# A change to a kernel

A Trainium2 kernel in raw Bass. Each change is traced through the code before it is run; then its result is given, and at the end why.

## The inputs

From the reference program:

~~~python
D_MODEL = 1024
BATCH = 1
SEQ = 256
DEPTH = 2
N_EVEN = (DEPTH + 1) // 2
N_ODD = DEPTH // 2
EPS = 1e-6
ATTN_WIDTH = D_MODEL // 2
CONV_WIDTH = D_MODEL // 2
DA_HEADS = 4
DA_HEAD_DIM = ATTN_WIDTH // (2 * DA_HEADS)
DA_V_DIM = 2 * DA_HEAD_DIM
Q_BLOCK = 128
CONV_KERNEL = 31
CONV_GROUPS = 8
AB_IN_WIDTH = 3 * ATTN_WIDTH + 2 * CONV_WIDTH
HGRN_HEADS = 8
HGRN_KDIM = D_MODEL // HGRN_HEADS
HGRN_VDIM = D_MODEL // HGRN_HEADS
HGRN_CHUNK = 32
HGRN_IN_WIDTH = 4 * D_MODEL
FFN_DENSE = 2816
N_EXPERTS = 8
TOP_K = 2
FFN_EXPERT = 3584
kernel_name = 'hybrid_diffattn_conformer_hgrn2_moe'
_drawn_inputs = setup_inputs
def setup_inputs(seed: int = 0) -> dict:
    key = jax.random.key(seed)
    ks = jax.random.split(key, 22)
    def normal(k, shape, scale):
        return jax.random.normal(k, shape, jnp.float32) * scale
    def gain(k, shape):
        return 1.0 + normal(k, shape, 0.02)
    return {
        'x': normal(ks[0], (BATCH, SEQ, D_MODEL), 1.0),
        'mix_norm': gain(ks[1], (DEPTH, D_MODEL)),
        'ffn_norm': gain(ks[2], (DEPTH, D_MODEL)),
        'ab_w_in': normal(ks[3], (N_EVEN, D_MODEL, AB_IN_WIDTH), D_MODEL ** -0.5),
        'ab_w_out': normal(ks[4], (N_EVEN, ATTN_WIDTH + CONV_WIDTH, D_MODEL), (ATTN_WIDTH + CONV_WIDTH) ** -0.5),
        'da_q_gain': gain(ks[5], (N_EVEN, DA_HEAD_DIM)),
        'da_k_gain': gain(ks[6], (N_EVEN, DA_HEAD_DIM)),
        'da_lambda': normal(ks[7], (N_EVEN, 4, DA_HEAD_DIM), 0.1),
        'da_subln': gain(ks[8], (N_EVEN, DA_V_DIM)),
        'conv_dw': normal(ks[9], (N_EVEN, CONV_KERNEL, CONV_WIDTH), CONV_KERNEL ** -0.5),
        'conv_dw_bias': normal(ks[10], (N_EVEN, CONV_WIDTH), 0.01),
        'conv_gn_gain': gain(ks[11], (N_EVEN, CONV_WIDTH)),
        'conv_gn_bias': normal(ks[12], (N_EVEN, CONV_WIDTH), 0.01),
        'hgrn_w_in': normal(ks[13], (N_ODD, D_MODEL, HGRN_IN_WIDTH), D_MODEL ** -0.5),
        'hgrn_lb_logits': normal(ks[14], (N_ODD, HGRN_HEADS * HGRN_KDIM), 0.5),
        'hgrn_norm': gain(ks[15], (N_ODD, D_MODEL)),
        'hgrn_w_out': normal(ks[16], (N_ODD, D_MODEL, D_MODEL), D_MODEL ** -0.5),
        'ffn_w_in': normal(ks[17], (N_EVEN, D_MODEL, 2 * FFN_DENSE), D_MODEL ** -0.5),
        'ffn_w_out': normal(ks[18], (N_EVEN, FFN_DENSE, D_MODEL), FFN_DENSE ** -0.5),
        'moe_router': normal(ks[19], (N_ODD, D_MODEL, N_EXPERTS), D_MODEL ** -0.5),
        'moe_w_in': normal(ks[20], (N_ODD, N_EXPERTS, D_MODEL, 2 * FFN_EXPERT), D_MODEL ** -0.5),
        'moe_w_out': normal(ks[21], (N_ODD, N_EXPERTS, FFN_EXPERT, D_MODEL), FFN_EXPERT ** -0.5),
    }
def setup_inputs(seed=0):
    import zlib
    import numpy as np
    out = dict(_drawn_inputs(seed))
    spreads = {}
    factors = {'da_k_gain': 9.224,
     'conv_dw_bias': 3.763,
     'conv_gn_gain': 13.393,
     'conv_gn_bias': 26.574,
     'hgrn_norm': 28.762,
     'da_subln': 6.353,
     'ffn_norm': 6.685}
    for name, (base, spread) in spreads.items():
        noise = np.random.default_rng([zlib.crc32(name.encode()), seed]).standard_normal(out[name].shape)
        drawn = base * np.exp(spread * noise) if base else spread * noise
        out[name] = __import__('jax').numpy.asarray(drawn.astype(out[name].dtype))
    for name, factor in factors.items():
        out[name] = (out[name] * factor).astype(out[name].dtype)
    return out
~~~

## The kernel

This version passes the check below. Parts that the changes do not touch are left out, as marked.

~~~python
import math
from contextlib import ExitStack
import concourse.bass as bass
from concourse import mybir
ALU = mybir.AluOpType
ACT = mybir.ActivationFunctionType
AX = mybir.AxisListType
F32 = mybir.dt.float32
F32R = mybir.dt.float32r
BF16 = mybir.dt.bfloat16
I8 = mybir.dt.int8
I32 = mybir.dt.int32
P = 128
T = 256
TT = T // P
D = 1024
# ... lines 17 to 20 left out
R = 6
S = 3
EPS = 1e-6
HEADS = 4
HD = 64
TAPS = 31
PE_TAPS = 15
# ... lines 28 to 33 stand in the diff
U_AB_OUT, N_OUT = 10, 4
U_FFN = 14
FFN_STEPS = 11
U_HG_IN, N_HG_IN = U_FFN + 3 * FFN_STEPS, 16
U_HG_OUT = U_HG_IN + N_HG_IN
U_MOE = U_HG_OUT + N_OUT
MC = 512
KH = KC // 2
MOE_STEPS = 7
STEP_UNITS = 6
MOE_UNITS = NE * MOE_STEPS * STEP_UNITS
# ... lines 45 to 55 left out
def build(nc, A, out):
    with ExitStack() as ctx:
        def sb(name, shape, dt=F32):
            return ctx.enter_context(nc.sbuf_tensor(name, shape, dt))
        def sem(name):
            return ctx.enter_context(nc.semaphore(name))
        bank = ctx.enter_context(nc.psum_tensor("bank", [P, 8, 512], F32))
# ... lines 63 to 67 left out
        xn = sb("xn", [P, TT, D])
        h_hl = sb("h_hl", [P, 2, KC, T], F32R)
        h_h, h_l = h_hl[:, 0, :, :], h_hl[:, 1, :, :]
        ident = sb("ident", [P, P])
        mean_all = sb("mean_all", [P, P])
        mean_64 = sb("mean_64", [P, P])
        before_b = sb("before_b", [P, P], BF16)
# ... lines 75 to 81 stand in the diff
        n_stat = sb("n_stat", [P, 4, 5, TT])
        router = sb("router", [P, KC, NE])
        flag = sb("flag", [P, 1], I32)
        warm = sb("warm", [P, 16])
        ident_h = sb("ident_h", [P, P], BF16)
        sb("spare", [P, 16])
        def phase(items):
            made = []
            with ExitStack() as inner:
                for n, shape, dt in items:
                    made.append(inner.enter_context(nc.sbuf_tensor(n, shape, dt)))
            return made
# ... lines 94 to 104 left out
        gate_f, up_f, silu_g, act_f, act_h, act_l = phase([
            ("gate_f", [P, 512], F32), ("up_f", [P, 512], F32), ("silu_g", [P, 512], F32), ("act_f", [P, 512], F32),
            ("act_h", [P, 2, 512], F32R), ("act_l", [P, 2, 512], F32R)])
        key_t, qry_t, val_n, lf_h, lf_l, att, dq, dk, decay, span, lmask, lb = phase([
            ("key_t", [P, HH, T], F32), ("qry_t", [P, HH, T], F32), ("val_n", [P, TT, D], F32),
            ("lf_h", [P, TT, D], F32R), ("lf_l", [P, TT, D], F32R), ("att", [P, HH, 3, P], F32),
# ... lines 111 to 124 stand in the diff
            return diag_a[:, n, :] if n < 16 else diag_b[:, n - 16, :]
        def qk_inv_of(i):
            return rs[:, i, :] if i < 2 else p_0[:, i - 2, :, :].rearrange("p h t -> p (h t)")
# ... lines 128 to 136 left out
        w_in = [sem(f"w_in{i}") for i in range(R)]
        w_high, w_used = sem("w_high"), sem("w_used")
        w_low = sem("w_low")
        x_in = [sem(f"x_in{tt}") for tt in range(TT)]
        par_in, lam_in, rout_in, gain_in = sem("par_in"), sem("lam_in"), sem("rout_in"), sem("gain_in")
        mix_in, mix_t, mix_cp = sem("mix_in"), sem("mix_t"), sem("mix_cp")
        half_high, half_low = sem("half_high"), sem("half_low")
        par_in_pool = sem("par_in_pool")
        par_t, par_cp = sem("par_t"), sem("par_cp")
        const, dve_const = sem("const"), sem("dve_const")
        n_sq, n_eps, n_rms, n_rs, n_xn, n_t, n_high, n_low = (
            sem(f"n_{k}") for k in "sq eps rms rs xn t high low".split())
        o_part, x_add = sem("o_part"), sem("x_add")
        lam_d, lam_e, sub_g, lb_d = sem("lam_d"), sem("lam_e"), sem("sub_g"), sem("lb_d")
        c_s, c_g, c_y, c_diag, c_pe, c_sum = (sem(k) for k in "c_s c_g c_y c_diag c_pe c_sum".split())
        qk_raw, qk_sq, qk_ms, qk_ln, qk_rs, q_n, v_cp = (sem(k) for k in "qk_raw qk_sq qk_ms qk_ln qk_rs q_n v_cp".split())
        s_sc, s_mx, s_nm, s_ex, s_rc, s_p0, s_w = (sem(k) for k in "s_sc s_mx s_nm s_ex s_rc s_p0 s_w".split())
        a_t, a_wt, a_o, a_sq, a_ms, a_ln, a_rs, a_of, a_h, a_l = (sem(f"a_{k}") for k in "t wt o sq ms ln rs of h l".split())
        g_m, g_c, g_sq, g_v, g_ln, g_rs, g_n, g_s, g_h, g_l = (sem(f"g_{k}") for k in "m c sq v ln rs n s h l".split())
        f_silu, f_mul, f_high, f_low = (sem(f"f_{k}") for k in "silu mul high low".split())
        f_gate, f_up = sem("f_gate"), sem("f_up")
        hg_ev, hg_d, hg_ln, hg_t, hg_h, hg_l, hg_gg, hg_z = (sem(f"hg_{k}") for k in "ev d ln t h l gg z".split())
        hd, hd_cp, sp_d, sp_e, sp_m, sp_k, sp_s, sp_c0, sp_c1 = (sem(k) for k in "hd hd_cp sp_d sp_e sp_m sp_k sp_s sp_c0 sp_c1".split())
        o_o, o_sq, o_ms, o_ln, o_rs, o_n, o_g, o_h, o_l = (sem(f"o_{k}") for k in "o sq ms ln rs n g h l".split())
        r_act, r_dve, r_lg, r_d, r_e, r_rank, r_flag = (sem(f"r_{k}") for k in "act dve lg d e rank flag".split())
# ... lines 162 to 167 stand in the diff
            return w.rearrange("(c p) f -> p c f", p=P)
        def out_rows(w):
            return w.rearrange("(s c p) d -> s p c d", p=P, c=OC)
        ab_in, ab_out = in_cols(A["ab_w_in"][0]), out_rows(A["ab_w_out"][0])
        ffn_in, ffn_out = in_cols(A["ffn_w_in"][0]), out_rows(A["ffn_w_out"][0])
        hg_in, hg_out = in_cols(A["hgrn_w_in"][0]), out_rows(A["hgrn_w_out"][0])
# ... lines 174 to 183 left out
        def wait_split(eng, u0, rounds=0):
            eng.wait_ge(w_low, u0 + 1 + R * rounds)
# ... lines 186 to 188 left out
            return v.rearrange("p a (b s r) -> p a b s r", s=2, r=h)[:, :, :, half, :]
        def moe_experts(r, body, fori):
            u, n0 = U_MOE + r * MOE_UNITS + 4, r * NE
# ... lines 192 to 198 stand in the diff
                    expert(e, e, 0, e % 2, e == NE - 1)
                return
            expert(0, 0, 0, 0, False)
            with fori(0, (NE - 2) // 2) as pair:
                for h in range(2):
                    expert(pair * 2 + (1 + h), 1 + h, pair * (2 * MOE_STEPS), 1 - h, False)
            expert(NE - 1, NE - 1, 0, 1, True)
        def last_scores(g):
            return g if g // 8 == 3 and g % 2 == 0 and g >= 26 else g - 1
        def load(sp, u0, view, src, rounds=0):
            if u0 >= R:
                wait_split(sp, u0 - R, rounds)
            sp.dma_start(view(raw, u0 % R), src).then_inc(w_in[u0 % R], 16)
        def split_high(act, u0, rounds=0):
            act.wait_ge(w_in[u0 % R], 16 * (u0 // R + 1) + 16 * rounds)
            if u0 >= S:
                act.wait_ge(w_used, u0 - S + 1 + R * rounds)
            act.activation(w_h[:, u0 % S, :], raw[:, u0 % R, :], ACT.Copy).then_inc(w_high, 1)
        def split_low(eng, u0, rounds=0):
            eng.wait_ge(w_high, u0 + 1 + R * rounds)
# ... lines 219 to 221 left out
        def param_rows(eng, done, *rows):
            for src, at in rows:
                v = src.rearrange("l (c p) -> (l c) p", p=P)
                eng.dma_start(par_rows[at:at + v.shape[0], :], v).then_inc(done, 16)
        @block.gpsimd
        def _(pool):
            made = [0]
            def step(ins):
                made[0] += 1
                ins.then_inc(const, 1)
                pool.wait_ge(const, made[0])
            def select(view, pattern, base, cm, op=ALU.is_ge, fill=0.0):
                step(pool.affine_select(out=view, in_=view, compare_op=op, fill=fill, base=base, pattern=pattern,
                                        channel_multiplier=cm))
# ... lines 236 to 245 left out
            with nc.allow_non_contiguous_dma(reason="small parameters, loaded once"):
                param_rows(pool, par_in_pool, (A["conv_dw_bias"], C_DWB), (A["conv_gn_gain"], C_GG), (A["conv_gn_bias"], C_GB))
                pool.dma_start(lam_rows[:], A["da_lambda"].rearrange("o a b -> o (a b)").to_broadcast([P, 4 * HD])).then_inc(lam_in, 16)
# ... lines 249 to 262 left out
            select(earlier[:], [[0, TT], [1, NE], [-1, NE]], -1, 0)
            for r in range(2):
                step(pool.iota(slot_no[:, r, :], pattern=[[1, P]], base=CAP * r + 1, channel_multiplier=0,
# ... lines 266 to 272 stand in the diff
            for c in range(2):
                for k in range(PE_TAPS):
                    col = (TAPS - PE_TAPS + k) * 4 + 2 + c
                    pool.tensor_scalar(diag(c * PE_TAPS + k), ident[:], dw[:, col:col + 1], None, ALU.mult).then_inc(c_diag, 1)
# ... lines 277 to 294 left out
            def gate_gain(heads):
                for h in heads:
                    pool.tensor_scalar(gate_t[:, h, :], gate_t[:, h, :], par[:, C_HN + h:C_HN + h + 1], None,
                                       ALU.mult).then_inc(hg_gg, 1)
# ... lines 299 to 302 left out
            for g in range(GROUPS):
# ... lines 304 to 308 left out
                for li in range(2):
                    if 2 * p + li < 7:
                        h = LEVELS[2 * p + li]
                        ins = pool.tensor_tensor(half_of(level_of(dk, g, li), h, 0), half_of(k, h, 0),
                                                 half_of(level_of(decay, g, li), h, 0), ALU.mult)
                    elif tt == 0:
                        ins = pool.tensor_tensor(level_of(dk, g, li), k, level_of(decay, g, li), ALU.mult)
                ins.then_inc(sp_k, 1)
            pool.wait_ge(hg_ev, 20)
# ... lines 318 to 323 stand in the diff
                sp.dma_start(x[:, tt, :], A["x"][0, tt * P:(tt + 1) * P, :]).then_inc(x_in[tt], 16)
            load(sp, U_AB_IN, as_in, ab_in[:, :, AB_ORDER[0]:AB_ORDER[0] + UC])
            sp.wait_ge(const, n_const["rows"])
            with nc.allow_non_contiguous_dma(reason="small parameters, loaded once"):
                sp.dma_start(dw_rows[0:TAPS * 4, :], A["conv_dw"].rearrange("o k (c p) -> (o k c) p", p=P)).then_inc(par_in, 16)
                param_rows(sp, par_in, (A["ffn_norm"], C_FFN), (A["hgrn_norm"], C_HN), (A["hgrn_lb_logits"], C_LB))
# ... lines 330 to 352 left out
            def moe_pair(u0, e, step, rounds):
                for up in range(2):
                    for half in range(2):
                        src = in_cols(w1[e])[:, half * KH:(half + 1) * KH, up * MOE_UP + step * MC:up * MOE_UP + (step + 1) * MC]
                        load(sp, u0 + 2 * up + half, as_half, src, rounds)
# ... lines 358 to 364 stand in the diff
                moe_rows(u0 if end else u0 + 4, e, j, rounds)
            def moe_round(r):
                moe_pair(U_MOE + r * MOE_UNITS, 0, 0, 0)
                moe_experts(r, moe_body, sp.Fori)
            moe_round(0)
            sp.wait_ge(r_flag, 1)
            over = sp.value_load(flag[0:1, 0:1], min_val=0, max_val=1)
            with sp.If(over > 0):
                moe_round(1)
# ... lines 374 to 380 stand in the diff
        def _(dve):
            dve.memset(eps[:], EPS).then_inc(dve_const, 1)
            def add_part(n, tt, half):
                if tt + half < 2:
                    dve.wait_ge(o_part, 3 * (n - 1) + 2 * tt + half + 1)
                else:
                    dve.wait_ge(w_used, (U_FFN, U_HG_IN, U_MOE)[n - 1])
                v = x[:, tt, half * 512:(half + 1) * 512]
                dve.tensor_tensor(v, bank[:, 4 + 2 * tt + half, :], v, ALU.add).then_inc(x_add, 1)
            def norm_eps(n, tt):
                dve.wait_ge(n_sq, 4 * n + 2 * tt + 1)
                dve.tensor_scalar(n_stat[:, n, 2, tt:tt + 1], n_stat[:, n, 0, tt:tt + 1], 1.0 / D, EPS, ALU.mult, ALU.add).then_inc(n_eps, 1)
            def norm_scale(n, tt):
# ... lines 394 to 396 left out
                for half in range(2):
                    v = slice(half * 512, (half + 1) * 512)
                    dve.tensor_scalar(xn[:, tt, v], x[:, tt, v], n_stat[:, n, 4, tt:tt + 1], None, ALU.mult).then_inc(n_xn, 1)
            def token_rows(tt):
                dve.wait_ge(gain_in, 16)
                dve.scalar_tensor_tensor(out=x_g[:, tt, :], in0=x[:, tt, :], scalar=n_stat[:, 3, 4, tt:tt + 1], in1=gain_row[:],
                                         op0=ALU.mult, op1=ALU.mult).then_inc(x_gain, 1)
            def token_rest(tt):
                dve.wait_ge(x_high, tt + 1)
                dve.tensor_tensor(x_g[:, tt, :], x_g[:, tt, :], x_b[:, 0, tt, :], ALU.subtract).then_inc(x_gain, 1)
            def token_low(tt):
                dve.wait_ge(x_mid, tt + 1)
                dve.tensor_tensor(x_b[:, 2, tt, :], x_g[:, tt, :], x_b[:, 1, tt, :], ALU.subtract).then_inc(x_low, 1)
# ... lines 410 to 422 left out
            def norm_low(n, col, parts=range(4)):
                for j in parts:
                    dve.wait_ge(n_high, 8 * n + 2 * j + 2)
                    b = j if n == 3 else 4 + j
                    for c in range(2):
                        dve.scalar_tensor_tensor(out=h_l[:, 2 * j + c, :], in0=bank[:, b, c * T:(c + 1) * T],
                                                 scalar=par[:, col + 2 * j + c:col + 2 * j + c + 1], in1=h_h[:, 2 * j + c, :],
                                                 op0=ALU.mult, op1=ALU.subtract).then_inc(n_low, 1)
# ... lines 431 to 447 left out
            dve.tensor_scalar(par[:, C_SUB:C_SUB + 1], par[:, C_SUB:C_SUB + 1], 1.0 - LAM_INIT, None, ALU.mult).then_inc(sub_g, 1)
            split_low(dve, 2)
            dve.wait_ge(lam_in, 16)
            for i in range(2):
                dve.tensor_tensor(lam_prod[:, i, :], lam_rows[:, 2 * i, :], lam_rows[:, 2 * i + 1, :], ALU.mult).then_inc(lam_d, 1)
            dve.wait_ge(lam_d, 2)
            dve.tensor_reduce(lam[:, 0:2], lam_prod[:], AX.X, ALU.add).then_inc(lam_d, 1)
            def conv_value(i):
                dve.wait_ge(c_s, i + 1)
                dve.tensor_tensor(conv_in[:, 2 * i:2 * i + 2, TAPS - 1:], bank[:, AB_BANK[2 * i], :].rearrange("p (a t) -> p a t", a=2),
                                  sig[:].rearrange("p (a t) -> p a t", a=2), ALU.mult).then_inc(c_g, 1)
            def conv_taps(i, first, end):
                if first == 0:
                    dve.wait_ge(c_g, i + 1)
                    for c in (2 * i, 2 * i + 1):
                        dve.tensor_scalar(conv_y[:, c, :], conv_in[:, c, 0:T], dw[:, c:c + 1], par[:, C_DWB + c:C_DWB + c + 1],
                                          ALU.mult, ALU.add).then_inc(c_y, 1)
                    first = 1
                with dve.Fori(first, end) as k:
                    for c in (0, 1):
                        ch = 2 * i + c
                        dve.wait_ge(c_y, k * 2 + (2 * TAPS * i + c - 1))
                        dve.scalar_tensor_tensor(out=conv_y[:, ch, :], in0=conv_in[:, ch, bass.ds(k, T)],
                                                 scalar=dw[:, bass.ds(k * 4 + ch, 1)], in1=conv_y[:, ch, :],
                                                 op0=ALU.mult, op1=ALU.add).then_inc(c_y, 1)
            def qk_norm(i):
# ... lines 474 to 476 left out
                for c in range(2) if i < 2 else (0,):
                    r = slice(HD * c, HD * (c + 1)) if i < 2 else slice(0, P)
                    dve.scalar_tensor_tensor(out=q_t[r, c, pair, :] if i < 2 else k_t[:, pair, :],
                                             in0=q_raw[r, i, :].rearrange("p (a t) -> p a t", a=2), scalar=par[r, col:col + 1],
                                             in1=qk_inv_of(i)[r, :].rearrange("p (a t) -> p a t", a=2),
                                             op0=ALU.mult, op1=ALU.mult).then_inc(q_n, 1)
# ... lines 483 to 497 left out
            dve.tensor_scalar(lam[:, 5:6], lam[:, 4:5], -LAM_INIT, None, ALU.add).then_inc(lam_d, 1)
            def row_max(b):
                n, w, idx = (4, P, 4 * b) if b < 2 else (2, T, 8 + 2 * (b - 2))
                dve.wait_ge(s_sc, b + 1)
                dve.tensor_reduce(smx[:, idx:idx + n], bank[:, 2 + b, 0:n * w].rearrange("p (n w) -> p n w", n=n),
                                  AX.X, ALU.max).then_inc(s_mx, 1)
                dve.wait_ge(s_mx, b + 1)
                dve.tensor_scalar(nmx[:, idx:idx + n], smx[:, idx:idx + n], -HD ** -0.5, None, ALU.mult).then_inc(s_nm, 1)
            def weights(qt, pr):
# ... lines 507 to 510 left out
                dve.tensor_scalar(rsum[:, 8 * qt + 4:8 * qt + 8], rsum[:, 8 * qt + 4:8 * qt + 8], lam[:, 5:6], None, ALU.mult).then_inc(s_rc, 1)
# ... lines 512 to 630 left out
            def own(q):
                tt, hq = q // 2, q % 2
                dve.wait_ge(hd, q + 1)
                dve.tensor_tensor(att[:, 4 * hq:4 * hq + 4, 2 * tt, :], bank[:, 2 + q, :].rearrange("p (h t) -> p h t", h=4),
                                  ident[:].unsqueeze(1).to_broadcast([P, 4, P]), ALU.mult).then_inc(hd_cp, 1)
# ... lines 636 to 687 left out
            for j in range(4):
                dve.wait_ge(o_rs, j + 1)
                dve.tensor_tensor(o_nrm(j), bank[:, O_BANK[j], :], o_inv(j), ALU.mult).then_inc(o_n, 1)
# ... lines 691 to 697 left out
                dve.tensor_tensor(v, v, gate_t[:, 2 * j:2 * j + 2, :], ALU.mult).then_inc(o_g, 1)
# ... lines 699 to 701 left out
            dve.memset(chosen[:], 0.0).then_inc(r_pad, 1)
            residual_norm(3)
            for k in range(ACT_CHUNKS, KC):
                dve.wait_ge(n_t, 4 * 3 + k // 2 + 1)
                dve.tensor_scalar(h_f[:, k, :], bank[:, k // 2, (k % 2) * T:(k % 2 + 1) * T], par[:, C_FFN + 8 + k:C_FFN + 9 + k], None,
                                  ALU.mult).then_inc(r_dve, 1)
            token_rest(0)
            done = [0]
            def step(ins):
                done[0] += 1
                ins.then_inc(r_d, 1)
                dve.wait_ge(r_d, done[0])
# ... lines 714 to 720 left out
            dve.tensor_tensor(above[:, 0, :, :, :], other, mine, ALU.is_gt).then_inc(r_d, 1)
# ... lines 722 to 741 left out
            def combine():
                dve.wait_ge(r_e, 1)
                step(dve.tensor_scalar(pick[:, 6, :], pick[:, 5, :], 1.0, None, ALU.add))
                step(dve.reciprocal(pick[:, 7, :], pick[:, 6, :]))
                step(dve.tensor_tensor(pick[:, 8, :], pick[:, 5, :], pick[:, 7, :], ALU.mult))
                step(dve.tensor_tensor(logit[:, 7, :, :], logit[:, 4, :, :], wide(pick[:, 7, :]), ALU.mult))
                step(dve.tensor_tensor(logit[:, 8, :, :], logit[:, 5, :, :], wide(pick[:, 8, :]), ALU.mult))
                step(dve.tensor_tensor(comb[:].rearrange("p (a e) -> p a e", a=TT)[:, :, 0:NE], logit[:, 7, :, :], logit[:, 8, :, :], ALU.add))
            def choose(e, r, b):
# ... lines 751 to 758 stand in the diff
            def gather_low(n, b):
                for i in range(2):
                    dve.wait_ge(m_hh, n * 2 + (i + 1))
                    dve.tensor_tensor(hs_l[:, b, 4 * i:4 * i + 4, :], bank[:, 5 + i, :].rearrange("p (c t) -> p c t", c=4),
                                      hs_h[:, b, 4 * i:4 * i + 4, :], ALU.subtract).then_inc(m_hl, 1)
            def moe_mul(s):
                dve.wait_ge(m_si, s + 1)
                dve.tensor_tensor(m_act[:], m_silu[:], bank[:, 1, :], ALU.mult).then_inc(m_mul, 1)
# ... lines 767 to 774 stand in the diff
                dve.wait_ge(w_used, u0 + 1 + R * rounds)
# ... lines 776 to 804 stand in the diff
                if not final:
                    split_low(dve, u0 + 8, rounds)
            turn = [0]
            def moe_round(r):
                turn[0] = r
# ... lines 810 to 816 stand in the diff
                    token_low(1)
                    dve.wait_ge(r_rank, 2)
                    step(dve.tensor_copy(logit[:, 9, :, :], bank[:, 3, 0:P].rearrange("p (a e) -> p a e", a=TT)[:, :, 0:NE]))
                    step(dve.tensor_tensor(logit[:, 10, 0, :], logit[:, 9, 0, :], logit[:, 9, 1, :], ALU.add))
                    step(dve.tensor_reduce(pick[:, 9, 0:1], logit[:, 10, 0, :], AX.X, ALU.max))
                    step(dve.tensor_scalar(pick[:, 10, 0:1], pick[:, 9, 0:1], CAP + 0.5, None, ALU.is_gt))
                    dve.tensor_copy(flag[:], pick[:, 10, 0:1]).then_inc(r_flag, 1)
# ... lines 824 to 826 left out
                gather_low(n0, 0)
                if r == 0:
                    split_low(dve, u + 1)
                    gates()
# ... lines 831 to 846 stand in the diff
                moe_round(1)
        @block.scalar
        def _(act):
# ... lines 850 to 856 left out
            act.wait_ge(const, n_const["rows"])
# ... lines 858 to 897 left out
            for half in range(2):
                v = slice(half * UNIT // 2, (half + 1) * UNIT // 2)
                act.wait_ge(w_in[0], 16)
                act.activation(w_h[:, 0, v], raw[:, 0, v], ACT.Copy).then_inc((half_high, w_high)[half], 1)
# ... lines 902 to 906 left out
            def values(u):
                act.activation(v_n[:, :, (u - 8) * UC:(u - 7) * UC], bank[:, AB_BANK[u], :].rearrange("p (a f) -> p a f", a=TT),
                               ACT.Copy).then_inc(v_cp, 1)
            for u in range(N_AB_IN):
                act.wait_ge(w_used, u + 1)
# ... lines 912 to 915 left out
                if 4 <= u < 8:
# ... lines 917 to 919 left out
                    act.activation(q_raw[:, i, :], bank[:, AB_BANK[u], :], ACT.Copy).then_inc(qk_raw, 1)
# ... lines 921 to 952 left out
            for h in range(HEADS):
                act.wait_ge(a_t, h + 1)
                act.activation(w_t[:, h, :], bank[:, 2 + h, 0:384], ACT.Copy).then_inc(a_wt, 1)
# ... lines 956 to 960 left out
            for b in range(2):
                act.wait_ge(a_of, b + 1)
                act.activation(h_h[:, 2 * b:2 * b + 2, :], q_raw[:, b, :].rearrange("p (a t) -> p a t", a=2), ACT.Copy).then_inc(a_h, 1)
# ... lines 964 to 988 left out
            def ffn_high(s0, j2, s_par):
                act.wait_ge(f_mul, s0 + j2 + 1)
                if s0 >= 2:
                    act.wait_ge(w_used, U_FFN + 3 * s0 - 1 + (j2 * 3))
                act.activation(act_h[:, s_par, :], act_f[:], ACT.Copy).then_inc(f_high, 1)
# ... lines 994 to 1020 left out
            for i in range(N_HG_IN - 1):
                if i == N_HG_IN - 2:
                    table(ACT.Exp)
                act.wait_ge(w_used, U_HG_IN + i + 1)
# ... lines 1025 to 1035 left out
                else:
                    act.activation(val_n[:, :, (i - 11) * UC:(i - 10) * UC], src, ACT.Copy).then_inc(hg_ev, 1)
# ... lines 1038 to 1043 left out
                if i == 13:
                    for q in range(4):
                        act.wait_ge(hg_t, q + 1)
                        tt, hq = q // 2, q % 2
                        act.activation(lf_h[:, tt, hq * 512:(hq + 1) * 512], bank[:, 2 + q, :], ACT.Copy).then_inc(hg_h, 1)
# ... lines 1049 to 1064 left out
            def head_high(j):
                act.wait_ge(o_g, j + 1)
                act.activation(out_h[:, 2 * j:2 * j + 2, :], o_nrm(j).rearrange("p (a t) -> p a t", a=2), ACT.Copy).then_inc(o_h, 1)
# ... lines 1068 to 1082 left out
            act.wait_ge(w_used, U_HG_OUT)
# ... lines 1084 to 1093 left out
            for tt in range(TT):
                act.wait_ge(x_gain, tt + 1)
                act.activation(x_b[:, 0, tt, :], x_g[:, tt, :], ACT.Copy).then_inc(x_high, 1)
            for tt in range(TT):
                act.wait_ge(x_gain, TT + tt + 1)
                act.activation(x_b[:, 1, tt, :], x_g[:, tt, :], ACT.Copy).then_inc(x_mid, 1)
            split_high(act, U_MOE + 2)
            table(ACT.Exp)
            def gather_high(n, b):
                for i in range(2):
                    act.wait_ge(m_gat, n * 2 + (i + 1))
                    act.activation(hs_h[:, b, 4 * i:4 * i + 4, :], bank[:, 5 + i, :].rearrange("p (c t) -> p c t", c=4), ACT.Copy).then_inc(m_hh, 1)
            def moe_gate(s, u0, rounds):
                act.wait_ge(w_used, u0 + 1 + R * rounds)
                if not (isinstance(s, int) and s == 0):
                    act.wait_ge(m_mul, s)
                act.activation(m_silu[:], bank[:, 0, :], ACT.Silu).then_inc(m_si, 1)
# ... lines 1111 to 1135 stand in the diff
                split_high(act, u0 + 4, rounds)
                moe_gate(s + 1, u0 + 1, rounds)
                split_high(act, u0 + 5, rounds)
                split_high(act, u0 + 6, rounds)
                if final:
                    moe_high(s + 1, 1 - b)
# ... lines 1142 to 1148 stand in the diff
                    act.activation(m_silu[:, 0:1], eps[:], ACT.Silu)
                    for i in range(3):
                        split_high(act, u + i)
                gather_high(n0, 0)
                split_high(act, u + 3)
                if r == 0:
                    act.wait_ge(r_d, n_const["exp"])
                    act.activation(pick[:, 5, :], pick[:, 4, :], ACT.Exp).then_inc(r_e, 1)
# ... lines 1157 to 1166 left out
            over = act.value_load(flag[0:1, 0:1], min_val=0, max_val=1)
# ... lines 1168 to 1170 left out
        def _(pe):
# ... lines 1172 to 1179 left out
            def unit_to_features(u0, b, rounds=0, norm=None, midway=None, halves=False):
# ... lines 1181 to 1196 left out
                last.then_inc(w_used, 1)
            def unit_wide(u0, b, rounds=0, norm=None):
# ... lines 1199 to 1209 left out
                last.then_inc(w_used, 1)
            def unit_to_tokens(u0, b, midway=None):
# ... lines 1212 to 1220 left out
                last.then_inc(w_used, 1)
            def unit_out(u0, ah, al, first, last_unit, rounds=0, midway=None):
# ... lines 1223 to 1242 left out
                last.then_inc(w_used, 1)
# ... lines 1244 to 1300 left out
            def conv_part(c, k0, k1):
                pe.wait_ge(c_diag, (c + 1) * PE_TAPS)
                for k in range(k0, k1):
                    first = TAPS - PE_TAPS + k
# ... lines 1305 to 1464 left out
            pe.wait_ge(r_d, n_const["sel"])
            pe.matmul(bank[:, 4, 0:P], before_b[:], chosen[:, 1:3, :], start=True, stop=False)
            pe.matmul(bank[:, 4, 0:P], ones_b[:], chosen[:, 0:2, :], start=False, stop=True).then_inc(r_rank, 1)
            pe.matmul(bank[:, 3, 0:P], ones_b[:], chosen[:, 1:3, :], start=True, stop=True).then_inc(r_rank, 1)
            keep_warm(3, 7)
            def gather(n, b):
                pe.wait_ge(m_sel, n * 2 + 2)
                for i in range(2):
# ... lines 1473 to 1478 left out
                    last.then_inc(m_gat, 1)
            def gather_first():
                def rows(i, parts, first, final):
                    for c in range(4):
                        f = slice((4 * i + c) * P, (4 * i + c + 1) * P)
                        for tt in range(TT):
                            for part in parts:
                                last = pe.matmul(bank[:, 5 + i, c * P:(c + 1) * P], x_b[:, part, tt, f], sel[:, 0, tt, :],
                                                 start=first and c + tt + part == 0, stop=final and tt == 1, skip_group_check=True)
                    return last
# ... lines 1489 to 1493 left out
                for i in range(2):
                    rows(i, (2,), False, True).then_inc(m_gat, 1)
            def turn_selection(b):
                for tt in range(TT):
                    last = pe.matmul(bank[:, 7, tt * P:(tt + 1) * P], sel[:, b, tt, :], ident_h[:], start=True, stop=True)
                last.then_inc(m_pt, 1)
            def scatter(tt, half, bk):
                v = slice(half * 512, (half + 1) * 512)
                pe.matmul(bank[:, bk, :], scat[:, tt * P:(tt + 1) * P], y_h[:, v], start=True, stop=False, skip_group_check=True)
                pe.matmul(bank[:, bk, :], scat[:, tt * P:(tt + 1) * P], y_l[:, v], start=False, stop=True,
                          skip_group_check=True).then_inc(m_sc, 1)
            def moe_in(u0, b, half, hb, rounds):
# ... lines 1506 to 1510 left out
                last.then_inc(w_used, 1)
# ... lines 1512 to 1516 left out
            def moe_out(u0, j, half_unit, b, rounds):
                wait_split(pe, u0, rounds)
                wh, wl = as_out(w_h, u0 % S), as_out(w_l, u0 % S)
                first, last_unit = j == 0 and half_unit == 0, j == MOE_STEPS - 1 and half_unit == 1
                for half in range(2):
                    v = slice(half * 512, (half + 1) * 512)
                    for c in range(OC):
                        t = slice((half_unit * OC + c) * P, (half_unit * OC + c + 1) * P)
                        last = three(bank[:, 3 + half, :], ma_h[:, b, t], ma_l[:, b, t], wh[:, c, v], wl[:, c, v],
                                     first and c == 0, last_unit and c == OC - 1)
# ... lines 1527 to 1543 stand in the diff
                        pe.wait_ge(m_hl, n * 2 + 4)
                    pe.wait_ge(m_si, s + 1)
                    moe_in(u0, 0, 0, nb, rounds)
                    moe_turn(s)
                    moe_in(u0 + 1, 0, 1, nb, rounds)
                    moe_in(u0 + 2, 1, 0, nb, rounds)
# ... lines 1550 to 1573 stand in the diff
                for half in range(2):
                    pe.wait_ge(m_hl, n0 * 2 + half + 1)
                    moe_in(u + half, 0, half, 0, 0)
                if r:
                    pe.wait_ge(m_mul, s0)
# ... lines 1579 to 1587 stand in the diff
            pe.wait_ge(r_flag, 1)
            over = pe.value_load(flag[0:1, 0:1], min_val=0, max_val=1)
            with pe.If(over > 0):
                moe_round(1)
# ... lines 1592 to 1607 left out
~~~

## The check

Each version is built for the chip and then run in the instruction-level simulator with its race detector on. The run must end, and the outputs must be finite and agree with the reference within bounds. A version can fail by a data race, a semaphore race, a deadlock, NaN or inf, wrong values, a read of memory that it has not written, or a refusal by the build. The simulator fills memory that was never written with NaN and refuses most reads of bytes that still belong to an earlier tile. The race detector takes semaphore waits and drains, with what follows from them, as order. Queue order serves between TensorE's matmuls and transposes, except in the row-tile case below; on another engine it does not order a compute instruction's write after an earlier compute instruction's read, whatever the distance. It also counts as data races, when nothing orders them, two engines on one PSUM bank and 32-partition quadrant, reads included; two matmuls from different row tiles of one tiling mode into one bank and quadrant; and two Pool instructions in which different Q7 cores both read or both write the same 16 partitions, the cores being counted from each operand's start partition. A wait on an engine's compute instruction covers its earlier compute instructions. Most reads of SBUF or PSUM bytes last written under another tensor's name are refused, padding included.

## Change 1, to the kernel above

~~~diff
--- before.py
+++ after.py
@@ -28,6 +28,7 @@
 HH = 8
 NE = 8
 CAP = 128
+NR = NE - 1
 LAM_INIT = 0.8 - 0.6 * math.exp(-0.3 * 0)
 NEG = -1.0e30
 U_AB_IN, N_AB_IN = 0, 10
@@ -75,7 +76,7 @@
         ones_b = sb("ones_b", [P, P], BF16)
         earlier = sb("earlier", [P, TT, NE, NE], I8)
         slot_no = sb("slot_no", [P, 2, P])
-        expert_no = sb("expert_no", [P, NE])
+        row_no = sb("row_no", [P, NE])
         par = sb("par", [P, P])
         dw = sb("dw", [P, P])
         eps = sb("eps", [P, 1])
@@ -111,14 +112,18 @@
             ("dq", [P, 2, 512], F32), ("dk", [P, 2, 512], F32), ("decay", [P, 2, 512], F32), ("span", [P, 5, 2, P], F32R),
             ("lmask", [P, 7, P], I8), ("lb", [P, 5, HH], F32)])
         (gain_row, x_g, x_b, sel, scat, hs_h, hs_l, m_silu, m_act, ma_h, ma_l, y_h, y_l,
-         h_f, logit, pick, above, chosen, rank, comb) = phase([
+         h_f, logit, pick, above, chosen, rank, comb, row_f, row_m, row_i, row_w) = phase([
             ("gain_row", [P, D], F32), ("x_g", [P, TT, D], F32), ("x_b", [P, 3, TT, D], BF16),
             ("sel", [P, 2, TT, P], BF16), ("scat", [P, T], F32R),
             ("hs_h", [P, 2, KC, P], F32R), ("hs_l", [P, 2, KC, P], F32R), ("m_silu", [P, MC], F32), ("m_act", [P, MC], F32),
             ("ma_h", [P, 2, MC], F32R), ("ma_l", [P, 2, MC], F32R), ("y_h", [P, D], F32R), ("y_l", [P, D], F32R),
             ("h_f", [P, KC, T], F32), ("logit", [P, 12, 2, NE], F32), ("pick", [P, 12, 2], F32),
             ("above", [P, 2, TT, NE, NE], F32), ("chosen", [P, 3, 64], BF16),
-            ("rank", [P, TT * (NE + 1)], F32), ("comb", [P, TT * (NE + 1)], F32)])
+            ("rank", [P, TT * (NE + 1)], F32), ("comb", [P, TT * (NE + 1)], F32),
+            ("row_f", [P, TT, NE], F32), ("row_m", [P, 4, TT, NE], F32),
+            ("row_i", [P, 2, TT], I32), ("row_w", [P, 4, TT], F32)])
+        y_f = gain_row
+        y_rows = nc.dram_tensor("y_rows", (NR * P, D), F32, kind="Internal").ap()
         out_h, out_l = (v[:].rearrange("p a d -> p (a d)").rearrange("p (c t) -> p c t", t=T) for v in (lf_h, lf_l))
         diag_a = xn[:].rearrange("p a (b t) -> p (a b) t", t=P)
         def diag(n):
@@ -162,6 +167,8 @@
         x_gain, x_high, x_mid, x_low, r_pad = sem("x_gain"), sem("x_high"), sem("x_mid"), sem("x_low"), sem("r_pad")
         m_sel, m_gat, m_pt, m_scat, m_hh, m_hl = (sem(f"m_{k}") for k in "sel gat pt scat hh hl".split())
         m_si, m_mul, m_t, m_ah, m_al, m_yh, m_yl, m_sc, m_add, m_o = (sem(f"m_{k}") for k in "si mul t ah al yh yl sc add o".split())
+        y_cp, y_out, y_row, y_add = (sem(f"y_{k}") for k in "cp out row add".split())
+        y_in = [sem(f"y_in{tt}") for tt in range(TT)]
         stored = sem("stored")
         n_const = {}
         def in_cols(w):
@@ -192,7 +199,7 @@
             s0 = n0 * MOE_STEPS
             def expert(e, at, rounds, parity, last):
                 for j in range(MOE_STEPS):
-                    body(e=e, n=e + n0, j=j, s=e * MOE_STEPS + (s0 + j), u0=u + (at * MOE_STEPS + j) * STEP_UNITS, rounds=rounds,
+                    body(e=e, n=e + n0, q=e + 1 if r else 0, j=j, s=e * MOE_STEPS + (s0 + j), u0=u + (at * MOE_STEPS + j) * STEP_UNITS, rounds=rounds,
                          hb=parity, b=(parity + j) % 2, first=at == 0, last=last)
             if r == 0:
                 for e in range(NE):
@@ -266,7 +273,7 @@
                                allow_small_or_imprecise_dtypes=True))
                 if CAP < P:
                     step(pool.memset(slot_no[:, r, CAP:P], -5.0))
-            step(pool.iota(expert_no[:], pattern=[[-1, NE]], base=NE, channel_multiplier=0,
+            step(pool.iota(row_no[:], pattern=[[P, NE]], base=-1, channel_multiplier=0,
                            allow_small_or_imprecise_dtypes=True))
             n_const["early"] = made[0]
             pool.wait_ge(par_cp, 2)
@@ -318,6 +325,17 @@
             gate_gain((HH - 2, HH - 1))
             pool.wait_ge(o_ms, 4)
             pool.dma_start(gain_row[:], A["ffn_norm"][1:2, :].to_broadcast([P, D])).then_inc(gain_in, 16)
+            for e in range(NR):
+                pool.wait_ge(y_cp, 2 * e + 2)
+                pool.dma_start(y_rows[e * P:(e + 1) * P, :], y_f[:]).then_inc(y_out, 16)
+            pool.wait_ge(y_out, 16 * NR)
+            pool.wait_ge(y_row, 2)
+            for k in range(2):
+                for tt in range(TT):
+                    if k:
+                        pool.wait_ge(y_add, tt + 1)
+                    pool.indirect_dma_start(out=x_g[:, tt, :], out_offset=None, in_=y_rows,
+                                            in_offset=bass.IndirectOffsetOnAxis(ap=row_i[:, k, tt:tt + 1], axis=0)).then_inc(y_in[tt], 16)
         @block.sync
         def _(sp):
             for tt in range(TT):
@@ -358,7 +376,7 @@
             def moe_rows(u0, e, step, rounds):
                 for half in range(2):
                     load(sp, u0 + half, as_out, out_rows(w2[e])[2 * step + half], rounds)
-            def moe_body(e, n, j, s, u0, rounds, hb, b, first, last):
+            def moe_body(e, n, q, j, s, u0, rounds, hb, b, first, last):
                 end = last and j == MOE_STEPS - 1
                 if not end:
                     moe_pair(u0, e if j < MOE_STEPS - 1 else e + 1, (j + 1) % MOE_STEPS, rounds)
@@ -374,7 +392,7 @@
             for half in range(2):
                 for tt in range(TT):
                     v = slice(half * 512, (half + 1) * 512)
-                    sp.wait_ge(m_add, over * (4 * NE) + (4 * NE - 3 + 2 * half + tt))
+                    sp.wait_ge(m_add, over * (4 * NE) + (1 + 2 * half + tt))
                     sp.dma_start(out[0, tt * P:(tt + 1) * P, v], x[:, tt, v]).then_inc(stored, 16)
             sp.wait_ge(stored, 16 * 4)
         @block.vector
@@ -751,8 +769,25 @@
                 for tt in range(TT):
                     dve.tensor_scalar(sel[:, b, tt, :], slot_no[:, r, :], rank[:, bass.ds(e + tt * (NE + 1), 1)], None,
                                       ALU.is_equal).then_inc(m_sel, 1)
-            def residual_part(e, n, tt, half, bk, done):
-                dve.wait_ge(m_sc, n * 4 + done)
+            def rows():
+                ranks = rank[:].rearrange("p (a e) -> p a e", a=TT)[:, :, 0:NE]
+                step(dve.tensor_scalar(row_m[:, 0, :, :], ranks, CAP + 0.5, None, ALU.is_lt))
+                dve.tensor_tensor(row_f[:], ranks, row_no[:].unsqueeze(1).to_broadcast([P, TT, NE]), ALU.add).then_inc(r_d, 1)
+                done[0] += 1
+                for k in range(2):
+                    step(dve.tensor_tensor(row_m[:, 1 + k, :, 0:NR], logit[:, 4 + k, :, 0:NR], row_m[:, 0, :, 0:NR], ALU.mult))
+                    step(dve.tensor_tensor(row_m[:, 3, :, 0:NR], row_m[:, 1 + k, :, 0:NR], row_f[:, :, 0:NR], ALU.mult))
+                    step(dve.tensor_reduce(row_w[:, k, :], row_m[:, 3, :, 0:NR], AX.X, ALU.add))
+                    dve.tensor_copy(row_i[:, k, :], row_w[:, k, :]).then_inc(y_row, 1)
+                    step(dve.tensor_reduce(row_w[:, 2 + k, :], row_m[:, 1 + k, :, 0:NR], AX.X, ALU.add))
+                    step(dve.tensor_tensor(row_w[:, 2 + k, :], row_w[:, 2 + k, :], pick[:, 7 + k, :], ALU.mult))
+            def row_sums(k):
+                for tt in range(TT):
+                    dve.wait_ge(y_in[tt], 16 * (k + 1))
+                    dve.scalar_tensor_tensor(out=x[:, tt, :], in0=x_g[:, tt, :], scalar=row_w[:, 2 + k, tt:tt + 1], in1=x[:, tt, :],
+                                             op0=ALU.mult, op1=ALU.add).then_inc(y_add, 1)
+            def residual_part(e, q, tt, half, bk, done):
+                dve.wait_ge(m_sc, q * 4 + done)
                 v = x[:, tt, half * 512:(half + 1) * 512]
                 dve.scalar_tensor_tensor(out=v, in0=bank[:, bk, :], scalar=comb[:, bass.ds(e + tt * (NE + 1), 1)], in1=v,
                                          op0=ALU.mult, op1=ALU.add).then_inc(m_add, 1)
@@ -767,8 +802,8 @@
             def moe_low(s, b):
                 dve.wait_ge(m_ah, s + 1)
                 dve.tensor_tensor(ma_l[:, b, :], bank[:, 2, :], ma_h[:, b, :], ALU.subtract).then_inc(m_al, 1)
-            def out_low(n, i):
-                dve.wait_ge(m_yh, n * 2 + (i + 1))
+            def out_low(q, i):
+                dve.wait_ge(m_yh, q * 2 + (i + 1))
                 dve.tensor_tensor(y_l[:, i * 512:(i + 1) * 512], bank[:, 3 + i, :],
                                   y_h[:, i * 512:(i + 1) * 512], ALU.subtract).then_inc(m_yl, 1)
             def mul_after(s, u0, rounds):
@@ -776,29 +811,34 @@
                 if not (isinstance(s, int) and s == 0):
                     dve.wait_ge(m_t, s)
                 moe_mul(s)
-            def moe_body(e, n, j, s, u0, rounds, hb, b, first, last):
+            def moe_body(e, n, q, j, s, u0, rounds, hb, b, first, last):
                 final, end = last and j == MOE_STEPS - 2, last and j == MOE_STEPS - 1
                 if end:
                     return
-                if j == 0 and not first:
+                scattered = turn[0] == 1 and not first
+                if j == 0 and scattered:
                     for i in range(2):
-                        out_low(n - 1, i)
+                        out_low(q - 1, i)
                 if j == 4 and not last:
                     gather_low(n + 1, 1 - hb)
                 split_low(dve, u0 + 3, rounds)
                 moe_low(s, b)
                 split_low(dve, u0 + 4, rounds)
-                if j in (1, 2) and not first:
-                    residual_part(e - 1, n - 1, j - 1, 0, 5, 2 * j - 1)
+                if j in (1, 2) and scattered:
+                    residual_part(e - 1, q - 1, j - 1, 0, 5, 2 * j - 1)
+                if j in (1, 3) and turn[0] == 0 and last:
+                    row_sums(j // 2)
                 if j == 3 and not last:
-                    if not first:
-                        dve.wait_ge(m_pt, n)
+                    if turn[0] == 0:
+                        dve.wait_ge(m_gat, n * 2)
+                    else:
+                        dve.wait_ge(m_pt, q)
                     choose(e + 1, turn[0], 1 - hb)
                 split_low(dve, u0 + 5, rounds)
                 mul_after(s + 1, u0 + 3, rounds)
                 split_low(dve, u0 + 6, rounds)
-                if j in (1, 2) and not first:
-                    residual_part(e - 1, n - 1, j - 1, 1, 6, 2 * j)
+                if j in (1, 2) and scattered:
+                    residual_part(e - 1, q - 1, j - 1, 1, 6, 2 * j)
                 if final:
                     moe_low(s + 1, 1 - b)
                 split_low(dve, u0 + 7, rounds)
@@ -810,7 +850,7 @@
                 u = U_MOE + r * MOE_UNITS
                 n0, s0 = r * NE, r * NE * MOE_STEPS
                 if r:
-                    dve.wait_ge(m_pt, n0)
+                    dve.wait_ge(m_pt, 1)
                 choose(0, r, 0)
                 if r == 0:
                     token_low(0)
@@ -831,16 +871,20 @@
                     split_low(dve, u + 2)
                     split_low(dve, u + 3)
                     combine()
+                    rows()
                 for i in (4, 5) if r == 0 else (3, 4, 5):
                     split_low(dve, u + i)
                 mul_after(s0, u + 3, 0)
                 split_low(dve, u + 6)
                 moe_experts(r, moe_body, dve.Fori)
+                q = NE if r else 0
                 for i in range(2):
-                    out_low(n0 + NE - 1, i)
+                    out_low(q, i)
+                if r == 0:
+                    dve.wait_ge(y_add, 2 * TT)
                 for i in range(2):
                     for tt in range(TT):
-                        residual_part(NE - 1, n0 + NE - 1, tt, i, (5 + tt, tt)[i], 2 * i + tt + 1)
+                        residual_part(NE - 1, q, tt, i, (5 + tt, tt)[i], 2 * i + tt + 1)
             moe_round(0)
             over = dve.value_load(flag[0:1, 0:1], min_val=0, max_val=1)
             with dve.If(over > 0):
@@ -1111,25 +1155,33 @@
             def moe_high(s, b):
                 act.wait_ge(m_t, s + 1)
                 act.activation(ma_h[:, b, :], bank[:, 2, :], ACT.Copy).then_inc(m_ah, 1)
+            def out_rows(n, i, used):
+                if i == 0:
+                    act.wait_ge(m_o, n + 1)
+                    if n:
+                        act.wait_ge(y_out, 16 * n)
+                else:
+                    act.wait_ge(w_used, used)
+                act.activation(y_f[:, i * 512:(i + 1) * 512], bank[:, 3 + i, :], ACT.Copy).then_inc(y_cp, 1)
             def out_high(n, i, used):
                 if i == 0:
                     act.wait_ge(m_o, n + 1)
                 else:
                     act.wait_ge(w_used, used)
                 act.activation(y_h[:, i * 512:(i + 1) * 512], bank[:, 3 + i, :], ACT.Copy).then_inc(m_yh, 1)
-            def moe_body(e, n, j, s, u0, rounds, hb, b, first, last):
+            def moe_body(e, n, q, j, s, u0, rounds, hb, b, first, last):
                 final, end = last and j == MOE_STEPS - 2, last and j == MOE_STEPS - 1
                 if end:
                     return
                 if j == 0 and not first:
                     for i in range(2):
-                        out_high(n - 1, i, u0 + R * rounds)
-                if j == 4:
-                    if not last:
-                        gather_high(n + 1, 1 - hb)
-                    act.wait_ge(m_pt, n + 1)
-                    if not first:
-                        act.wait_ge(m_sc, n * 4)
+                        (out_high if turn[0] else out_rows)(n - 1, i, u0 + R * rounds)
+                if j == 4 and not last:
+                    gather_high(n + 1, 1 - hb)
+                if j == 4 and (turn[0] or last):
+                    act.wait_ge(m_pt, q + 1)
+                    if turn[0]:
+                        act.wait_ge(m_sc, q * 4)
                     act.activation(scat[:], bank[:, 7, 0:T], ACT.Copy).then_inc(m_scat, 1)
                 split_high(act, u0 + 3, rounds)
                 moe_high(s, b)
@@ -1142,7 +1194,9 @@
                 split_high(act, u0 + 7, rounds)
                 if not final:
                     split_high(act, u0 + 8, rounds)
+            turn = [0]
             def moe_round(r):
+                turn[0] = r
                 u = U_MOE + r * MOE_UNITS
                 n0, s0 = r * NE, r * NE * MOE_STEPS
                 if r:
@@ -1527,17 +1581,20 @@
                     if last_unit and half == 0:
                         last.then_inc(m_o, 1)
                 last.then_inc(w_used, 1)
-            def moe_body(e, n, j, s, u0, rounds, hb, b, first, last):
+            def moe_body(e, n, q, j, s, u0, rounds, hb, b, first, last):
                 final, end = last and j == MOE_STEPS - 2, last and j == MOE_STEPS - 1
                 if not end:
                     if j == 4:
                         if not last:
-                            if not first:
-                                pe.wait_ge(m_add, n * 4)
+                            if turn[0]:
+                                pe.wait_ge(m_add, q * 4)
+                            elif not first:
+                                pe.wait_ge(m_hl, n * 2 + 2)
                             gather(n + 1, 1 - hb)
-                        if not first:
-                            pe.wait_ge(m_scat, n)
-                        turn_selection(hb)
+                        if turn[0]:
+                            pe.wait_ge(m_scat, q)
+                        if turn[0] or last:
+                            turn_selection(hb)
                     nb = hb
                     if j == MOE_STEPS - 1:
                         nb = 1 - hb
@@ -1550,24 +1607,26 @@
                     moe_in(u0 + 3, 1, 1, nb, rounds)
                 pe.wait_ge(m_al, s + 1)
                 if j == 0 and not first:
-                    pe.wait_ge(m_yl, n * 2)
+                    pe.wait_ge(*((m_yl, q * 2) if turn[0] else (y_cp, n * 2)))
                 uo = u0 if end else u0 + 4
                 moe_out(uo, j, 0, b, rounds)
                 if final:
                     moe_turn(s + 1)
                 moe_out(uo + 1, j, 1, b, rounds)
-                if j in (0, 1) and not first:
+                if j in (0, 1) and turn[0] and not first:
                     if j == 0:
-                        pe.wait_ge(m_scat, n)
+                        pe.wait_ge(m_scat, q)
                     else:
-                        pe.wait_ge(m_add, n * 4 - 2)
+                        pe.wait_ge(m_add, q * 4 - 2)
                     for half in range(2):
                         scatter(j, half, 5 + half)
+            turn = [0]
             def moe_round(r):
+                turn[0] = r
                 u = U_MOE + r * MOE_UNITS
                 n0, s0 = r * NE, r * NE * MOE_STEPS
                 if r:
-                    pe.wait_ge(m_add, 4 * n0)
+                    pe.wait_ge(m_add, 4)
                     gather(n0, 0)
                 else:
                     gather_first()
@@ -1579,9 +1638,10 @@
                 for half in range(2):
                     moe_in(u + 2 + half, 1, half, 0, 0)
                 moe_experts(r, moe_body, pe.Fori)
-                pe.wait_ge(m_scat, n0 + NE)
+                q = NE if r else 0
+                pe.wait_ge(m_scat, q + 1)
                 for half in range(2):
-                    pe.wait_ge(m_yl, (n0 + NE - 1) * 2 + half + 1)
+                    pe.wait_ge(m_yl, q * 2 + half + 1)
                     for tt in range(TT):
                         scatter(tt, half, (5 + tt, tt)[half])
             moe_round(0)
~~~

### Trace

1. Hunks in order.
- `NR = 7`; `expert_no` becomes `row_no`.
- The last phase gains `row_f`, `row_m`, `row_i`, `row_w`. `y_f` aliases `gain_row`, and `y_rows` is a DRAM tensor of 896x1024.
- New semaphores: `y_cp`, `y_out`, `y_row`, `y_add`, `y_in[2]`.
- `moe_experts` passes `q`, and the iota gives 128e-1.
- Pool stores seven blocks and issues four row gathers into `x_g`.
- SP's `m_add` thresholds change.
- DVE gains `rows` and `row_sums`; scatter-side counts use `q`, and `choose` waits `m_gat` in round 0.
- ACT gains `out_rows` into `y_f`; `scat` in round 0 is copied for the last expert only.
- PE waits `y_cp` or `m_hl` in round 0, and `turn_selection` and scatters in round 0 serve only expert 7.

2. Space. `row_f` is 64 B, `row_m` 256, `row_i` 16 and `row_w` 32, so growth is 368 B per partition. The MoE phase goes from about 74096 to 74464 B. Lines 63 to 67 and another phase are left out, so the total cannot be formed. Growth is small.

3. Names. Is `expert_no` still read? No printed line reads it; the unprinted ones (714 to 741 among them) cannot be checked. The ACT-local `out_rows` hides the outer helper only inside ACT, where no printed line needs the helper. SP keeps the outer one. `turn` is assigned before any body runs on PE and ACT.

4. Index arithmetic. `slot_no[:, 0, :]` is 1..128, so ranks are 1-based. `row_f` = rank + 128e - 1: expert 0 rank 1 gives row 0, expert 3 rank 5 gives 388, expert 6 rank 128 gives 895, the last row. A choice of expert 7, or a rank above 128.5, is masked: index 0, weight 0. Row 0 is written and finite. Unused slots have zero selection columns, so their rows are zeros. `logit[:, 4]` and `logit[:, 5]` carry the two choices, as `combine` multiplies them by `pick[7]` and `pick[8]`; `rows` uses `pick[:, 7 + k, :]`. Expert 7 is excluded by `0:NR` and added by `residual_part`, so nothing counts twice.

5. `rows()` hazards on DVE, where the Trainium skill says the per-op drain does not make a read after write safe. `row_f` increments `r_d` without an immediate wait, but the next `step` waits for `done[0]`, which includes it, before `row_m[3]` reads `row_f`. `row_m[3]` is rewritten for k=1 after the k=0 reduce was waited for. `row_i` is converted from a waited `row_w[:, k, :]`. Every slice read, `0:NR` included, was written under its own name. ACT's and PE's `r_d` thresholds, `exp` and `sel`, come earlier in the same stream, so the extra increments cannot meet them early.

Is `row_no` visible to DVE? Pool waits `const` after the iota, later issues the gain DMA, and DVE waits `gain_in`. That orders it.

6. `y_f` over `gain_row`. The last reader is `token_rows`, which increments `x_gain`; ACT waits `x_gain` 1 and 2 before `x_high`, long before `out_rows`. First trip: expert 1, j=0, `out_rows(0, ...)` waits `m_o >= 1`, copies bank 3, waits `w_used >= u0`, copies bank 4; `y_cp` = 2. Pool waits 2 and stores rows 0..127. Middle, expert 4: `out_rows(3)` waits `y_out >= 48`, three stores landed, before overwriting. Last, expert 7: `out_rows(6)` waits 96; `y_cp` = 14; Pool's e=6 waits 14. No two stores fly together, so sharing `y_out` is sound.

7. Banks 3 and 4. At expert n, j=0, PE waits `y_cp >= 2n` before the starting `moe_out`; for n=1 that is 2, for n=7 it is 14. Does ACT need something later on PE? `m_o` 7 and the final unit of expert 6 come in the preceding body, so there is no cycle. While bank 3 is copied, PE finishes bank 4, a different bank.

8. Row gathers. Pool waits `y_out >= 112` and `y_row >= 2`. `y_row` comes after `token_low(0)` and `token_low(1)` on DVE, the last reads of `x_g`; ACT's `x_mid` reads were waited for by `token_low`. So writing `x_g` is ordered, and all 896 rows have landed. For k=1, tile 0 waits `y_add >= 1` and tile 1 waits 2, each covering DVE's read of that tile. DVE waits 16 then 32 on `y_in[tt]`; the second DMA is issued only after the first was consumed, so no increment mixing. The offset slice is [P, 1] int32 and the issuer is Pool, where indirect DMA belongs.

9. Could `row_sums(0)` at expert 7, j=1 block for ever? It needs `y_cp` 14 from ACT at j=0 and two earlier DVE increments. Nothing there waits on later DVE work. `row_sums(1)` at j=3 needs `y_add`, from j=1. The chain ends.

10. `x` updates. k=1 reads `x` after k=0's write, through `y_add`, the DMA and `y_in`. The final `residual_part` follows `dve.wait_ge(y_add, 2 * TT)` = 4. Earlier reads of `x` by `token_rows` are ordered through `x_gain` and `x_high`.

11. Buffers whose guards were removed. `choose(n+1)` writes `sel[1-hb]`, last read by gather n-1, since round 0 no longer turns it. `m_gat >= 2n` covers gathers 0..n-1. For n=6, 12 covers gather 5, the last reader of `sel[1]`. Expert 7's selection then survives until j=4. Banks 5 and 6: gather n+1 waits `m_hl >= 2n+2`, and for n=0 PE has already waited 1 and 2 at round start. `gather_low` follows ACT's read through `m_hh`. Final scatters into 5 and 6 come after PE waited `n*2 + 4` at expert 6, that is 16. Bank 7 is used once in round 0.

12. Counts after round 0: `m_pt` 1, `m_scat` 1, `m_sc` 4, `m_add` 4, `m_yh` 2, `m_yl` 2. Round 1, e=0, q=1: PE waits `m_add` 4 and `m_scat` 1, ACT `m_pt` 2 and `m_sc` 4, all reachable. e=1, q=2: `out_low(1)` waits `m_yh` 3 and 4; PE waits `m_yl` 4, `m_scat` 2, `m_add` 6 and later 8; residuals wait `m_sc` 5 to 8. Last: q=8, `m_yh` 17 and 18, `m_scat` 9, `m_sc` 33..36. SP waits 1..4 or 33..36 on `m_add`, in the DVE order half then tile. `choose` for round 1 waits `m_pt` 1, then q; `sel[1]` was turned by then. `scat` is rewritten only after `m_sc` 4q.

13. Weighing. Every traced order closes. What stays open is builder-side: hidden uses of `expert_no`, the unprinted space total, and acceptance of the internal DRAM tensor. The riskiest new access is the gather overwriting `x_g` from `y_rows`, closed by `pool.wait_ge(y_out, 16 * NR)` with `pool.wait_ge(y_row, 2)`. The forecast is a pass.

Verdict before the run: it passes the check (chance of passing: 80 in 100).

### Result

The version passed the check. It also gave the right result on a Trainium2 chip.

## Why change 1 passed

A near version failed with a semaphore race:

~~~text
SemaphoreRace: DVE (I-4459) waits for semaphore $242 y_in >= 16, which can be met by Pool (I-415) (incremented it to 16) and also by Pool (I-418) (incremented it to 32): on hardware the wait may pass after either.
~~~

From that version to this one:

~~~diff
--- before.py
+++ after.py
@@ -168,5 +168,6 @@
         m_sel, m_gat, m_pt, m_scat, m_hh, m_hl = (sem(f"m_{k}") for k in "sel gat pt scat hh hl".split())
         m_si, m_mul, m_t, m_ah, m_al, m_yh, m_yl, m_sc, m_add, m_o = (sem(f"m_{k}") for k in "si mul t ah al yh yl sc add o".split())
-        y_cp, y_out, y_row, y_in, y_add = (sem(f"y_{k}") for k in "cp out row in add".split())
+        y_cp, y_out, y_row, y_add = (sem(f"y_{k}") for k in "cp out row add".split())
+        y_in = [sem(f"y_in{tt}") for tt in range(TT)]
         stored = sem("stored")
         n_const = {}
@@ -335,5 +336,5 @@
                         pool.wait_ge(y_add, tt + 1)
                     pool.indirect_dma_start(out=x_g[:, tt, :], out_offset=None, in_=y_rows,
-                                            in_offset=bass.IndirectOffsetOnAxis(ap=row_i[:, k, tt:tt + 1], axis=0)).then_inc(y_in, 16)
+                                            in_offset=bass.IndirectOffsetOnAxis(ap=row_i[:, k, tt:tt + 1], axis=0)).then_inc(y_in[tt], 16)
         @block.sync
         def _(sp):
@@ -783,5 +784,5 @@
             def row_sums(k):
                 for tt in range(TT):
-                    dve.wait_ge(y_in, 16 * (2 * k + tt + 1))
+                    dve.wait_ge(y_in[tt], 16 * (k + 1))
                     dve.scalar_tensor_tensor(out=x[:, tt, :], in0=x_g[:, tt, :], scalar=row_w[:, 2 + k, tt:tt + 1], in1=x[:, tt, :],
                                              op0=ALU.mult, op1=ALU.add).then_inc(y_add, 1)
~~~

The riskiest place is the pair of row gathers per round `k`. For `k` = 0 Pool issues tile 0 and tile 1 back to back, so two DMAs are in flight at once, each adding 16 on completion.

In the near version both added to one `y_in`, and DVE waited `16 * (2 * k + tt + 1)`. The first wait, for 16, was meant for tile 0. The message says that `y_in >= 16` can be met by Pool (I-415) or by Pool (I-418), likely the gathers of tiles 0 and 1 for `k` = 0. DVE could then read `x_g[:, 0, :]` before its rows had landed. The DMA page states the rule: two DMAs in flight must not share a semaphore on which the count of the first alone is awaited, since the later one's engine completions can fill the count.

Here `y_in[tt]` gives each tile its own semaphore. The only reuse is across `k`, and there `pool.wait_ge(y_add, tt + 1)` holds the second gather until DVE, past `dve.wait_ge(y_in[tt], 16 * (k + 1))`, has consumed the first. So 16 has one source and 32 one more.

The shared `y_out` is safe for a like reason: ACT's `act.wait_ge(y_out, 16 * n)` precedes the copy that lets Pool issue the next store.

The trace in hindsight. The forecast was right. Step 8 decided it: one semaphore per tile, and the second gather issued only after the first was consumed, "so no increment mixing". Step 6 gave the matching argument for `y_out`. Recounted, 112 for `y_out`, 4 for `y_add` and the round 1 counts up to `m_sc` 36 hold. Step 13 ranked the overwrite of `x_g` as the riskiest access; the near run shows the completion count beside it was the place that broke. The result settles the open doubts over left-out uses of `expert_no`, the space total and the internal DRAM tensor. Step 4's reading that `logit` 4 and 5 hold the two choices rested on left-out lines, inferred from `combine`.

To carry over. When a change issues several DMAs before the first is waited for, check that no two in flight add to one semaphore on which a partial count is awaited; where a semaphore is reused, find the wait that holds the next DMA until the earlier count was consumed, or at least until the increments it counts have all arrived.
